# A change to a kernel

A Trainium2 kernel in raw Bass. Each change is traced through the code before it is run; then its result is given, and at the end why.

## The inputs

From the reference program:

~~~python
D_MODEL = 1024
BATCH = 1
SEQ = 1024
DEPTH = 1
DEC_BATCH = 8
DEC_SEQ = 4
PAST_LEN = 4096
PAGE_SIZE = 128
MIX_ATTN = D_MODEL // 2
N_HEADS = 8
HEAD_DIM = MIX_ATTN // N_HEADS
N_KV_HEADS = 2
GROUP = N_HEADS // N_KV_HEADS
CONV_CH = D_MODEL - MIX_ATTN
CONV_W = 31
CMP_BLOCK = 32
CMP_STRIDE = 16
CMP_HID = 2 * HEAD_DIM
SLC_BLOCK = 64
TOP_K = 16
WINDOW = 512
Q_BLOCK = 128
D_FF = 4 * D_MODEL
PLE_DIM = 256
Q_COLS = N_HEADS * HEAD_DIM
KV_COLS = 2 * N_KV_HEADS * HEAD_DIM
GATE_COLS = 3 * N_HEADS
CONV_COLS = 2 * CONV_CH
N_IN = Q_COLS + 3 * KV_COLS + GATE_COLS + CONV_COLS
EPS = 1e-6
NEG = -1e30
FORCE_BONUS = 1e4
kernel_name = "nsa_conformer_parallel_heads_step"
F32 = jnp.float32
~~~

The reference program's inputs, by name, type and shape:

~~~text
x_prompt: float32 [1, 1024, 1024]
x_sample: float32 [8, 4, 1024]
p_prompt: float32 [1, 1, 1024, 256]
p_sample: float32 [1, 8, 4, 256]
cache_cmp_kv: float32 [1, 320, 128, 2, 2, 64]
cache_slc_kv: float32 [1, 320, 128, 2, 2, 64]
cache_win_kv: float32 [1, 8, 512, 2, 2, 64]
state_conv: float32 [1, 8, 30, 512]
page_table: int32 [8, 32]
g_attn: float32 [1, 1024]
w_in: float32 [1, 1024, 2328]
w_cmp1: float32 [1, 2, 32, 64, 128]
w_cmp2: float32 [1, 2, 128, 64]
pe_cmp: float32 [1, 2, 32, 64]
conv_w: float32 [1, 31, 512]
conv_b: float32 [1, 512]
ln_conv_g: float32 [1, 512]
ln_conv_b: float32 [1, 512]
w_out: float32 [1, 1024, 1024]
g_mlp: float32 [1, 1024]
w_up: float32 [1, 1024, 4096]
w_down: float32 [1, 4096, 1024]
g_ple: float32 [1, 1024]
w_ple: float32 [1, 256, 1024]
w_ple_gate: float32 [1, 1024, 1024]
g_final: float32 [1024]
~~~

## The kernel

This version passes the check below. Parts that the changes do not touch are left out, as marked.

~~~python
from contextlib import ExitStack
import concourse.bass as bass
from concourse import mybir
ALU = mybir.AluOpType
ACT = mybir.ActivationFunctionType
AX_X = mybir.AxisListType.X
F32 = mybir.dt.float32
F32R = mybir.dt.float32r
I32 = mybir.dt.int32
ds = bass.ds
P = 128
D = 1024
KT = D // P
T = 1024
QB = T // P
B, NEW = 8, 4
SR = B * NEW
R = T + SR
# ... lines 19 to 21 left out
NPG = PAST // PAGE
N_POOL = 320
H, KVH, G, DH = 8, 2, 4, 64
PAIRS = H // KVH
KVC = 2 * KVH * DH
C, CW = 512, 31
CT = C // P
# ... lines 29 to 43 left out
def after(eng, sem, n):
    if isinstance(n, int) and n <= 0:
        return
    eng.wait_ge(sem, n)
# ... lines 48 to 52 left out
class Chip:
# ... lines 54 to 57 left out
    def at(self, name, shape, dtype, offset):
        return self.nc.alloc_sbuf_tensor_at(name, shape, dtype, offset=self.base + offset)
    def sem(self, name):
        s = self.nc.alloc_semaphore(name=name)
        self.sems.append(s)
        return s
# ... lines 64 to 67 left out
    def store(self, eng, out, in_):
        eng.dma_start(out, in_).then_inc(self.stored, 16)
# ... lines 70 to 72 left out
RSTD_OFF = 33 * K1
KCS_OFF = RSTD_OFF + 4352
VCS_OFF = KCS_OFF + 8 * K1
SMALL_OFF = VCS_OFF + 8 * K1
AREA = 58 * K1
def build_program(nc, a):
    with ExitStack() as ctx:
        c = Chip(nc, ctx)
        c.a = a
        small = [SMALL_OFF]
# ... lines 83 to 104 left out
        c.QB = keep("QB", [P, B, 32])
# ... lines 106 to 114 left out
class Weights:
    def __init__(self, c, name, off, raw_slots=1, nk=KT, split_off=None):
        self.c, self.nk, self.raw_slots = c, nk, raw_slots
        self.raw = [c.at(f"{name}_raw{s}", [P, nk, P], F32, off + 512 * nk * s) for s in range(raw_slots)]
# ... lines 119 to 126 left out
        self.free = c.sem(f"{name}_psum_free")
    def load(self, sp, t, s, parts):
        rs = s % self.raw_slots
        after(sp, self.lo_ready, t - self.raw_slots + 1)
        for index, src in parts:
            sp.dma_start(self.raw[rs][index], src).then_inc(self.loaded[rs], 16)
    def split_hi(self, act, t, s, n_parts, nk=None):
# ... lines 134 to 138 left out
        self.c.nc.scalar.activation(self.hi[s][:, 0:nk, :], self.raw[rs][:, 0:nk, :], ACT.Copy).then_inc(self.hi_ready, 1)
    def split_lo(self, pool, t, s, nk=None):
        nk = nk or self.nk
        after(pool, self.hi_ready, t + 1)
        self.c.nc.gpsimd.tensor_tensor(self.lo[s][:, 0:nk, :], self.raw[s % self.raw_slots][:, 0:nk, :],
                                       self.hi[s][:, 0:nk, :].bitcast(F32), ALU.subtract).then_inc(self.lo_ready, 1)
# ... lines 145 to 168 left out
VW, VS, VC, KC, KS, KW = range(4, 10)
TILES = [("b", 0), ("a", 0), ("kv", KC), ("b", 1), ("a", 1), ("kv", VC), ("b", 2), ("a", 2), ("kv", VS), ("b", 3), ("a", 3), ("kv", VW),
# ... lines 171 to 173 left out
NR = QB + 1
# ... lines 175 to 179 left out
NQD = NPG // 8
# ... lines 181 to 196 left out
def n_rows(r):
    return P if r < QB else SR
# ... lines 199 to 202 left out
def front(c):
# ... lines 204 to 206 left out
    c.V = c.at("V", [P, QB, 2, P], F32, B1_OFF)
    rowbuf = [c.at(f"rowbuf{s}", [P, 3 * KVC], F32, B1_OFF + 8192 + 3072 * s) for s in range(2)]
    c.Vn = c.at("Vn", [P, 2, P], F32, B1_OFF + 14336)
# ... lines 210 to 216 left out
    crow = c.at("crow", [SR, 2, C], F32, RSTD_OFF)
    gT = c.at("gT", [P, R], F32, RSTD_OFF)
    rs = c.at("ln_rs", [P, R], F32, RSTD_OFF)
    lsq = c.at("ln_sq", [P, CT, CH], F32, B1_OFF + 8192)
    x_rows = [c.at(f"x_rows{r}", [P, D], F32, PROJ_OFF + 4096 * r) for r in range(NR)]
    c.proj = c.at("proj", [P, 10, R], F32, PROJ_OFF)
    u = c.at("u", [P, CT, HIST + R], F32, U_OFF)
    us = c.at("us", [P, CT, B, HIST + NEW], F32, US_OFF)
    Ahi = c.at("Ahi", [P, KT, R], F32R, A_OFF)
    Alo = c.at("Alo", [P, KT, R], F32R, A_OFF + 33792)
    t_conv = c.at("t_conv", [CW, C], F32, W1_OFF)
# ... lines 228 to 233 left out
    s_prod = [c.at(f"sampled_prod{s}", [P, CT, B, NEW], F32, REST_OFF + 512 * s) for s in range(2)]
    peT = c.at("peT", [P, 32], F32, REST_OFF + 1024)
    ss = c.at("x_sums", [P, NR], F32, REST_OFF + 1152)
    x_rstd = c.at("x_rstd", [P, NR], F32, REST_OFF + 1216)
    warm = c.at("warm", [P, 1], F32, REST_OFF + 1280)
# ... lines 239 to 244 stand in the diff
    raw = [c.at(f"raw{s}", [P, 4, 8 * DH], F32, raw_at[s]) for s in range(4)]
    relaid = [c.at(f"relaid{s}", [P, 4, 8 * DH], F32, relaid_at[s]) for s in range(4)]
    NC = 16 * NPG // 2
    Xhi = [c.at(f"Xhi{s}", [P, 8, NC + 2], F32R, A_OFF + 8256 * s) for s in range(2)]
    Xlo = [c.at(f"Xlo{s}", [P, 8, NC + 2], F32R, A_OFF + 8256 * (2 + s)) for s in range(2)]
    hid = c.at("hid", [P, 2, NC], F32, WRAW_OFF)
    c.q = c.at("q_back", [P, PAIRS, R], F32, U_OFF)
# ... lines 252 to 254 left out
    q_dram = nc.dram_tensor("q_spill", [P, PAIRS * R], F32, kind="Internal").ap()
# ... lines 256 to 261 left out
    g_loaded, g_spread, g_kept, x_loaded = c.sem("g_loaded"), c.sem("g_spread"), c.sem("g_rows_kept"), [c.sem(f"x_rows_loaded{r}") for r in range(NR)]
# ... lines 263 to 265 left out
    read = [c.sem("bank_a_read"), c.sem("bank_b_read")]
    x_hi = c.sem("x_hi_ready")
    x_sent = [c.sem(f"x_sent{s}") for s in range(4)]
# ... lines 269 to 275 stand in the diff
    w1_late, w1_loaded, w1_hi, w1_lo, w2_loaded = c.sem("w1_late_loaded"), [c.sem("w1_loaded0"), c.sem("w1_loaded1")], c.sem("w1_hi"), c.sem("w1_lo"), c.sem("w2_loaded")
    raw_loaded = [[c.sem(f"raw_loaded_{queue}{s}") for s in range(4)] for queue in ("sp", "pool")]
    padded, pe_hi, pe_lo, bias_kept = c.sem("x_padded"), c.sem("pe_hi"), c.sem("pe_lo"), c.sem("bias_kept")
# ... lines 279 to 284 left out
    conv_taps = CT * CW
    cs_pages = a["cache_cmp_kv"].rearrange("o n (q e) c h d -> (o n) q (e c h d)", e=2)
    cp_pages = a["prompt_cmp"].rearrange("o b (n q e) c h d -> (o b n) q (e c h d)", e=2, q=DH)
    with (nc.psum_tensor("ps_p0", [P, NCH, 512], F32) as ps0, nc.psum_tensor("ps_p1", [P, NCH, 512], F32) as ps1,
          nc.psum_tensor("ps_a", [P, 512], F32) as ps_a, nc.psum_tensor("ps_b", [P, 512], F32) as ps_b, nc.Block() as block):
        ps = (ps0, ps1)
        small = (ps_a, ps_b)
        ps_x, ps_h, ps_o = (ps1[:, 0, :], ps1[:, 1, :]), (ps1[:, 2, :], ps0[:, 0, :]), (ps0[:, 1, :], ps0[:, 2, :])
        def u_ready(eng, r):
            t = TILES.index(("a", r))
            eng.wait_ge(free[t % 2], t // 2 + 1)
        def both_read(eng, name):
            for half in range(2):
                eng.wait_ge(read[half], aux(name) + 1)
        def load_quad(eng, engine_type, part, g):
            s = g % 4
            if g == 0:
                eng.wait_ge(rows_sent[0], sent_from(0, QB - 2))
                eng.wait_ge(rows_sent[1], sent_from(1, QB - 1))
            elif g == 1:
# ... lines 305 to 311 stand in the diff
            if g == 0:
                pages = [cp_pages[n:n + 1] for n in range(4 * part, 4 * part + 4)]
            else:
                b, q = (g - 1) // NQD, (g - 1) % NQD
                _, at = nc.values_load_multi_w_load_instructions(
                    c.pages[0:1, ds(b * NPG + (8 * q + 4 * part), 4)], engines=[engine_type], min_val=0, max_val=N_POOL - 1)
# ... lines 318 to 324 stand in the diff
                src = a["x_prompt"][0, P * r:P * r + P, :] if r < QB else a["x_sample"].rearrange("b t f -> (b t) f")
                sp.dma_start(x_rows[r][0:n_rows(r), :], src).then_inc(x_loaded[r], 16)
            def weights(t):
                kind, n = TILES[t]
                if kind == "q":
                    parts = [((slice(0, P), slice(0, KT), slice(DH * e, DH * e + DH)), w_in[:, :, DH * n + e * G * DH:DH * n + e * G * DH + DH]) for e in range(2)]
# ... lines 331 to 334 left out
            def store_rows(r):
                both_read(sp, f"rows{r}")
                for e, (name_p, name_s) in enumerate(kv_out):
                    src = rowbuf[r % 2][:, KVC * e:KVC * e + KVC]
                    if r < QB:
# ... lines 340 to 342 left out
                    elif e < 2:
                        sp.dma_start(a[name_s][0].rearrange("b t c h d -> (b t) (c h d)"), src[0:SR, :]).then_inc(rows_sent[r % 2], 16)
                    else:
                        for b in range(B):
                            sp.dma_start(a[name_s][0, b, WIN - NEW:WIN].rearrange("t c h d -> t (c h d)"),
                                         src[NEW * b:NEW * b + NEW, :]).then_inc(rows_sent[r % 2], 16)
            for r in X_BATCHES[0]:
                rows(r)
            weights(0)
            for r in X_BATCHES[1]:
                rows(r)
            weights(1)
            for r in X_BATCHES[2]:
                rows(r)
            for t in range(2, 16):
                weights(t)
# ... lines 359 to 391 stand in the diff
            sp.wait_ge(crow_sent, 32)
            sp.wait_ge(g_moved, 96)
            sp.wait_ge(c.q_back, 16)
        @block.gpsimd
        def _(pool):
# ... lines 397 to 406 left out
            nc.gpsimd.iota(t_i[0:DH, 12:16], pattern=[[1, PAIRS]], base=127 + 1 - 3, channel_multiplier=0).then_inc(made, 1)
            pool.wait_ge(made, 8)
            nc.gpsimd.iota(t_i[DH:P, 12:16], pattern=[[1, PAIRS]], base=127 + 5 - 3, channel_multiplier=0).then_inc(made, 1)
            pool.wait_ge(made, 9)
            nc.gpsimd.memset(u[:, :, 0:HIST], 0.0).then_inc(u_zero, 1)
            nc.gpsimd.memset(c.QB[:], 0.0).then_inc(zeroed, 1)
            pool.wait_ge(scaled, NR)
            nc.gpsimd.memset(c.Vn[:], 0.0).then_inc(zeroed, 1)
            nc.gpsimd.memset(c.VcP[:], 0.0).then_inc(zeroed, 1)
            pool.wait_ge(zeroed, 3)
            shape = [P, CT, B, NEW]
            y_s = c.y[:, :, T:R].rearrange("p k (b t) -> p k b t", t=NEW)
            def new_u(r):
                u_ready(pool, r)
                nc.gpsimd.tensor_copy(us[:, r, :, HIST:HIST + NEW], u[:, r, HIST + T:HIST + R].rearrange("p (b t) -> p b t", t=NEW)).then_inc(s_new, 1)
            def tap(k):
                if k == 0:
                    pool.wait_ge(s_new, CT)
                    both_read(pool, "state")
                    pool.wait_ge(masked, 10)
                else:
                    pool.wait_ge(s_added, k)
                w = c.conv_w[:, :, k:k + 1].rearrange("p k (o t) -> p k o t", o=1).to_broadcast(shape)
                nc.gpsimd.tensor_tensor(s_prod[k % 2][:], us[:, :, :, k:k + NEW], w, ALU.mult).then_inc(s_made, 1)
# ... lines 431 to 452 stand in the diff
                nc.gpsimd.memset(Xlo[s][:, :, 128:NC + 2].bitcast(F32), 0.0).then_inc(padded, 1)
            for g in range(4, 1 + NQD * B):
                load_quad(pool, mybir.EngineType.Pool, 1, g)
        @block.scalar
        def _(act):
# ... lines 458 to 461 left out
            for n, name in enumerate(("conv_b", "ln_conv_g", "ln_conv_b")):
                act.dma_start(t_rows[32 + n * CT:32 + (n + 1) * CT, :], a[name].rearrange("o (k p) -> (o k) p", p=P)).then_inc(loaded, 16)
# ... lines 464 to 470 left out
            def square(r):
                n = n_rows(r)
# ... lines 473 to 480 left out
            def high(r):
                n = n_rows(r)
                for half in range(2):
                    act.wait_ge(turned[half], aux(f"xn{r}") + 1)
                    nc.scalar.activation(Ahi[:, 4 * half:4 * half + 4, P * r:P * r + n], small[half][:, 0:4 * n].rearrange("p (k n) -> p k n", n=n),
                                         ACT.Copy).then_inc(x_hi, 1)
            def keep_x(r):
                n, m = n_rows(r), X_KEPT_ORDER.index(r)
                for half in range(2):
# ... lines 490 to 492 left out
                    else:
                        act.wait_ge(turned[half], aux(f"xT{r}") + 1)
                        src = small[half]
# ... lines 496 to 498 left out
                    i = nc.scalar.activation(x_out[slot][:, :, 0:n], src[:, 0:4 * n].rearrange("p (k n) -> p k n", n=n), ACT.Copy)
                    i.then_inc(x0_kept if m < 2 else read[half], 1)
                if m < 2:
                    act.wait_ge(x0_kept, 2 * m + 2)
                else:
                    both_read(act, f"xT{r}")
# ... lines 505 to 507 left out
            def keep_state():
                for s in range(2):
                    act.wait_ge(turned[s], aux("state") + 1)
                    nc.scalar.activation(us[:, :, 4 * s:4 * s + 4, 0:HIST], small[s][:, 0:480].rearrange("p (k b t) -> p k b t", k=CT, b=4),
                                         ACT.Copy).then_inc(read[s], 1)
            def keep_conv():
                for e in range(2):
                    act.wait_ge(turned[e], aux("conv") + 1)
                    nc.scalar.activation(crow[:, e, :], small[e][0:SR, :], ACT.Copy).then_inc(read[e], 1)
# ... lines 517 to 527 stand in the diff
                src = ps[t % 2][:, :, 0:CH]
                if kind == "b":
                    nc.scalar.activation(three(u[:, n, HIST:HIST + R]), src, ACT.Sigmoid).then_inc(free[t % 2], 1)
                elif kind == "kv":
                    nc.scalar.activation(three(c.proj[:, n, :]), src, ACT.Copy).then_inc(free[t % 2], 1)
# ... lines 533 to 539 stand in the diff
                    act.wait_ge(ln_scaled, NCH)
                    t = 2 * SILU_UNITS.index(n) + k // 2
                    nc.scalar.activation(c.y[:, t, :], c.y[:, t, :], ACT.Silu, bias=c.conv_v[:, 2, t:t + 1],
                                         scale=c.conv_v[:, 1, t:t + 1]).then_inc(ln_done, 1)
            def hi(n):
                for k, g in enumerate(quads_of(n)):
# ... lines 546 to 551 left out
                    nc.scalar.activation(Xhi[n % 2][:, :, 64 * k:64 * k + 64], ps_x[v % 2].rearrange("p (n j) -> p j n", j=8), ACT.Copy).then_inc(hi_ready, 1)
                    silu(n, k)
            def pe_high(cc):
                act.wait_ge(padded, 2 * cc + 1)
                act.wait_ge(masked, 11)
                nc.scalar.activation(Xhi[cc][:, :, 128:130].rearrange("p j x -> p x j"), peT[:, 16 * cc:16 * cc + 16].rearrange("p (x j) -> p x j", j=8),
                                     ACT.Copy).then_inc(pe_hi, 1)
# ... lines 559 to 561 left out
            for half in range(2):
                nc.scalar.activation(g_rows[:, 512 * half:512 * half + 512], small[half][:], ACT.Copy).then_inc(g_kept, 1)
# ... lines 564 to 581 left out
            for t in range(2, NT):
# ... lines 583 to 593 left out
                if t == 8:
                    both_read(act, "state")
                    for s in range(4):
                        act.wait_ge(x_sent[s], 16 * (5 if s < 2 else 4))
                    act.dma_start(w1raw[0][:], a["w_cmp1"][0, 0].rearrange("(j e) d n -> (e d) j n", e=2)).then_inc(w1_loaded[0], 16)
                if t == 10:
# ... lines 600 to 605 stand in the diff
                        nc.scalar.activation(c.KnT[:, e, :], c.proj[:, KS + e, T:R], ACT.Copy)
                if t == 18:
                    act.wait_ge(zeroed, 1)
                    act.wait_ge(free[1], 9)
                    act.wait_ge(free[0], 9)
                    for e in range(KVH):
                        for g in range(G):
                            h = G * e + g
                            i = nc.scalar.activation(c.QB[DH * e:DH * e + DH, :, NEW * h:NEW * h + NEW],
# ... lines 615 to 624 stand in the diff
                    epilogue(t)
            pe_high(1)
            def gelu(n):
                b = UNITS[n][0]
# ... lines 629 to 633 left out
                if b is None:
                    nc.scalar.activation(c.pe_bias[:, cc:cc + 1], ps_h[n % 2][:, 128:129], ACT.Copy).then_inc(bias_kept, 1)
# ... lines 636 to 646 left out
            for n in range(NU):
                if n:
                    hi(n)
                if n == 1:
                    act.wait_ge(w1_late, 16)
                    nc.scalar.activation(w1hi[1][:, 8:16, :], w1raw[1][:, 8:16, :], ACT.Copy).then_inc(w1_hi, 1)
# ... lines 653 to 657 left out
        def _(pe):
# ... lines 659 to 669 left out
            def begin(half, name):
                pe.wait_ge(read[half], aux(name))
            def side(name):
# ... lines 673 to 699 left out
                else:
                    n = n_rows(r)
                    pe.wait_ge(free[1], 7)
                    pe.wait_ge(free[0], 7)
# ... lines 704 to 715 left out
            def turn(n, part):
                quads = quads_of(n)
                half = len(quads) // 2
                for k in range(half * part, half * part + half):
# ... lines 720 to 724 left out
                    elif v == 0:
                        pe.wait_ge(free[1], 9)
# ... lines 727 to 731 left out
            for half in range(2):
                nc.tensor.matmul(small[half][:], c.ones[0:1, :], g_row[:, 512 * half:512 * half + 512], start=True, stop=True).then_inc(g_spread, 1)
# ... lines 734 to 761 left out
            for t in range(2, NT):
                pe.wait_ge(W.lo_ready, t + 1)
                pe.wait_ge(free[t % 2], t // 2)
# ... lines 765 to 776 left out
            def layer1(n, part):
                cc = head_of(n, 0) // 2
                w = NC
                if part == 0 and n == 0:
                    pe.wait_ge(hi_ready, 2)
                    pe.wait_ge(pe_hi, 1)
                    pe.wait_ge(w1_lo, 1)
                elif part == 0:
# ... lines 785 to 787 left out
                    if n == 1:
                        pe.wait_ge(pe_lo, 2)
                        pe.wait_ge(w1_lo, 2)
                        pe.wait_ge(free[0], 10)
                elif n == 1:
                    pe.wait_ge(w1_lo, 3)
                kinds = ((w1hi, Xhi), (w1hi, Xlo), (w1lo, Xhi))
                js = range(8 * part, 8 * part + 8)
# ... lines 796 to 809 left out
            def layer2(n):
# ... lines 811 to 814 left out
                elif n == 0:
                    pe.wait_ge(w2_loaded, 32)
                    pe.wait_ge(free[0], 10)
# ... lines 818 to 831 left out
            def norm(n):
# ... lines 833 to 838 left out
                elif 1 <= j <= NCH and step == 0:
                    pe.wait_ge(ln_added, 2 * j)
                    if j == 1:
                        pe.wait_ge(read[1], aux("rows8") + 1)
# ... lines 843 to 845 left out
            for n in range(NU):
# ... lines 847 to 853 left out
                if n == 1:
                    pe.wait_ge(free[0], 10)
# ... lines 856 to 866 left out
        def _(dve):
# ... lines 868 to 879 left out
            def constants():
# ... lines 881 to 883 left out
                V_.tensor_copy(c.conv_w[:], ps1[:, 2, 64:64 + CT * 32].rearrange("p (k w) -> p k w", w=32)[:, :, 0:CW]).then_inc(masked, 1)
                V_.tensor_copy(peT[:], ps1[:, 2, 192:224]).then_inc(masked, 1)
            def variance(r):
                x = x_rstd[0:n_rows(r), r:r + 1]
                dve.wait_ge(squared, r + 1)
                V_.tensor_scalar(x, ss[0:n_rows(r), r:r + 1], 1.0 / D, EPS, ALU.mult, ALU.add).then_inc(x_var, 1)
# ... lines 890 to 900 left out
            def low(r):
                n = n_rows(r)
                for half in range(2):
                    dve.wait_ge(x_hi, 2 * r + half + 1)
                    x = (slice(0, P), slice(4 * half, 4 * half + 4), slice(P * r, P * r + n))
                    V_.tensor_tensor(Alo[x], small[half][:, 0:4 * n].rearrange("p (k n) -> p k n", n=n), Ahi[x].bitcast(F32),
                                     ALU.subtract).then_inc(read[half], 1)
# ... lines 908 to 910 left out
            def tap():
                ks = [k for k in range(CT) if ready[0] > k and done[k] < CW]
                if not ks:
                    return
                k = min(ks, key=lambda k: (-1 if last[k] is None else last[k], k))
                n = done[k]
                y, x, w = c.y[:, k, 0:T], u[:, k, n:n + T], c.conv_w[:, k, n:n + 1]
                if n == 0:
                    if k == 0:
                        dve.wait_ge(u_zero, 1)
                    u_ready(dve, k)
                    dve.wait_ge(masked, 10)
                    i = V_.tensor_scalar(y, x, w, c.conv_v[:, 0, k:k + 1], ALU.mult, ALU.add)
                else:
                    dve.wait_ge(conv_step, last[k] + 1)
                    i = V_.scalar_tensor_tensor(out=y, in0=x, scalar=w, in1=y, op0=ALU.mult, op1=ALU.add)
                i.then_inc(conv_step, 1)
                last[k] = steps[0]
                steps[0] += 1
                done[k] += 1
            ready = [0]
            def gated(t):
                n = TILES[t][1]
                dve.wait_ge(free[(t - 1) % 2], (t - 1) // 2 + 1)
                dve.wait_ge(W.done, t + 1)
                x = three(u[:, n, HIST:HIST + R])
                V_.tensor_tensor(x, ps[t % 2][:, :, 0:CH], x, ALU.mult).then_inc(free[t % 2], 1)
                ready[0] = n + 1
            def weights_low(t):
                dve.wait_ge(W.hi_ready, t + 1)
                V_.tensor_tensor(W.lo[t % 2][:], W.raw[0][:], W.hi[t % 2][:].bitcast(F32), ALU.subtract).then_inc(W.lo_ready, 1)
# ... lines 942 to 954 left out
            for t in range(1, NT):
                if t > 1:
                    tap()
                if t + 1 < NT:
                    weights_low(t + 1)
                for m in range(0 if t == 1 else 6 if TILES[t][0] == "a" else 7):
                    tap()
                if TILES[t][0] == "a":
                    gated(t)
                if t == 12:
                    dve.wait_ge(w1_hi, 1)
                    V_.tensor_tensor(w1lo[0][:], w1raw[0][:], w1hi[0][:].bitcast(F32), ALU.subtract).then_inc(w1_lo, 1)
            while steps[0] < conv_taps:
                tap()
            def lo(n, k):
                v = turns_before(n) + k
                dve.wait_ge(hi_ready, v + 1)
                x = (slice(0, P), slice(0, 8), slice(64 * k, 64 * k + 64))
                V_.tensor_tensor(Xlo[n % 2][x], ps_x[v % 2].rearrange("p (n j) -> p j n", j=8), Xhi[n % 2][x].bitcast(F32), ALU.subtract).then_inc(lo_ready, 1)
# ... lines 974 to 984 stand in the diff
                elif g > 4:
                    dve.wait_ge(pages_turned, 4 + NQD * 4 * ((g - 5) // NQD) + 3 * NQD + (g - 5) % NQD + 1)
                for i in range(4):
                    x = V_.tensor_copy(relaid[s][:, i, :].rearrange("p (m e d) -> p m e d", e=2, d=DH),
                                       raw[s][:, i, :].rearrange("p (e m d) -> p m e d", e=2, d=DH))
                x.then_inc(relaid_ready, 1)
            def keep(n):
                b, ch = UNITS[n]
                dve.wait_ge(l2_done, n + 1)
                head = slice(DH * (ch % 2), DH * (ch % 2) + DH)
# ... lines 995 to 1001 left out
                else:
                    V_.tensor_copy(c.VcS[:, :, b, head], ps_o[n % 2][:, 0:2 * DH].rearrange("p (f d) -> p f d", d=DH)).then_inc(l2_kept, 1)
            def norm(n):
                j, step = divmod(n - FIRST_NORM, 3)
                if 0 <= j < NCH:
# ... lines 1007 to 1011 left out
                    if step == 0:
                        if j:
                            dve.wait_ge(ln_var, j)
                        else:
                            dve.wait_ge(s_added, CW)
# ... lines 1017 to 1023 stand in the diff
                        V_.scalar_tensor_tensor(out=c.y[:, :, part], in0=ps_a[:, 0:CH].rearrange("p (o n) -> p o n", o=1).to_broadcast([P, CT, CH]),
                                                scalar=-1.0 / C, in1=c.y[:, :, part], op0=ALU.mult, op1=ALU.add).then_inc(ln_centred, 1)
                    else:
# ... lines 1027 to 1031 left out
            def norm_scale(n, k):
                if n not in SCALE_UNITS or k % 2 == 0:
                    return
                j = SCALE_UNITS.index(n)
# ... lines 1036 to 1039 left out
                else:
                    dve.wait_ge(ln_stat, NCH + 2 + j)
                    V_.tensor_tensor(c.y[:, :, part], c.y[:, :, part], rs[:, part].rearrange("p (o n) -> p o n", o=1).to_broadcast([P, CT, CH]),
                                     ALU.mult).then_inc(ln_scaled, 1)
# ... lines 1044 to 1053 stand in the diff
                dve.wait_ge(padded, 2 * cc + 2)
                dve.wait_ge(pe_hi, cc + 1)
                x = (slice(0, P), slice(0, 8), slice(128, 130))
                V_.tensor_tensor(Xlo[cc][x].rearrange("p j x -> p x j"), peT[:, 16 * cc:16 * cc + 16].rearrange("p (x j) -> p x j", j=8),
                                 Xhi[cc][x].rearrange("p j x -> p x j").bitcast(F32), ALU.subtract).then_inc(pe_lo, 1)
            relay(2)
            for n in range(NU):
                b, ch = UNITS[n]
                for k, g in enumerate(quads_of(n)):
# ... lines 1063 to 1066 left out
                    elif ch == 3 and b + 1 < B and k % 2 == 1:
                        relay(g + NQD - 1)
                        relay(g + NQD)
                    norm_scale(n, k)
                if n == 1:
                    value_weights_low(1)
                if n == 2:
                    dve.wait_ge(turned[0], aux("gate") + 1)
                    dve.wait_ge(g_moved, 48)
                    V_.tensor_copy(c.gate_p[:].rearrange("p q g -> p (q g)"), ps_a[:, 0:24 * QB]).then_inc(gate_kept, 1)
# ... lines 1077 to 1081 left out
class NextNorm:
    def __init__(self, c, name, gain, x_ready, sq, before=0):
        self.c, self.gain, self.sq = c, gain, sq
        self.x_ready, self.before = x_ready, before
# ... lines 1086 to 1099 left out
    def dve(self, dve, j, s):
        c, nc = self.c, self.c.nc
        after(dve, self.hi, j + 1)
        nc.vector.scalar_tensor_tensor(out=c.Alo2[:, ds(j, 1), :].rearrange("p o r -> p (o r)"), in0=c.xT[:, ds(j, 1), :].rearrange("p o r -> p (o r)"),
                                       scalar=c.gains[:, self.gain, ds(j, 1)],
                                       in1=c.Ahi2[:, ds(j, 1), :].rearrange("p o r -> p (o r)").bitcast(F32), op0=ALU.mult, op1=ALU.subtract).then_inc(self.lo, 1)
# ... lines 1106 to 1165 left out
GRP, ROWS = 4, 32
# ... lines 1167 to 1178 left out
RAW_PLACE = (AREA + 8192, RAW_OFF, HIY_OFF, HIY_OFF + 8192, AREA)
def attend(c, ps):
    nc, a = c.nc, c.a
    S = [c.at(f"S{i}", [P, KVH, width_of(i)], F32, S_OFF + 2 * S_PLACE[i]) for i in range(QB)]
# ... lines 1183 to 1190 left out
    raw = [c.at(f"s_raw{s}", [P, 8, 256], F32, RAW_PLACE[s]) for s in range(5)]
# ... lines 1192 to 1239 left out
        at = branch_columns(i)
# ... lines 1241 to 1258 left out
    def quad_at(st, after_start):
        return next((z for z in range(NZ) if START[z] + after_start == st), None)
# ... lines 1261 to 1267 left out
    for st in range(NS):
# ... lines 1269 to 1317 left out
    raw_loaded = [c.sem(f"s_raw_loaded{s}") for s in range(5)]
# ... lines 1319 to 1324 left out
    def page(h, bb, j):
        return raw[h % 5][:, 4 * (bb % 2) + j, :]
    def on_sp(sp):
        for h in range(2 * NZ):
# ... lines 1329 to 1331 left out
            for bb in (2 * (h % 2), 2 * (h % 2) + 1):
                b = GRP * group_of(z) + bb
                if place(z) == 0:
                    sp.dma_start(raw[h % 5][:, 4 * (bb % 2):4 * (bb % 2) + 4, :], win[b]).then_inc(raw_loaded[h % 5], 16)
                else:
                    _, pages = nc.values_load_multi_w_load_instructions(
                        c.pages[0:1, ds(b * NPG + 4 * (place(z) - 1), 4)], engines=[mybir.EngineType.SP], min_val=0, max_val=N_POOL - 1)
                    for j in range(4):
                        sp.dma_start(page(h, bb, j), cache[ds(pages[j], 1)].rearrange("o t f -> (o t) f")).then_inc(raw_loaded[h % 5], 16)
    def on_pool(pool):
# ... lines 1342 to 1354 left out
        nc.gpsimd.iota(t_seq[:], pattern=[[1, B], [0, NEW]], base=0, channel_multiplier=0, **f).then_inc(iotas, 1)
        nc.gpsimd.iota(t_tok[:], pattern=[[0, B], [1, NEW]], base=0, channel_multiplier=0, **f).then_inc(iotas, 1)
# ... lines 1357 to 1392 left out
    def on_pe(pe):
# ... lines 1394 to 1406 left out
        def qk(n, ch):
# ... lines 1408 to 1410 left out
            for br, k0, w in CHUNKS[n][ch]:
                for e in range(KVH):
                    rows = slice(DH * e, DH * e + DH)
# ... lines 1414 to 1427 left out
        def pv(k):
# ... lines 1429 to 1432 left out
            for j, (br, kb, _) in enumerate(BLOCKS[n][b0:b0 + 2]):
                for e in range(KVH):
                    rows = slice(DH * e, DH * e + DH)
# ... lines 1436 to 1440 left out
        def first_scores(gr):
            s = score_banks(("f", gr))
            for bb in range(GRP):
                b = GRP * gr + bb
                rows = slice(ROWS * bb, ROWS * bb + ROWS)
# ... lines 1446 to 1453 left out
        def turn_keys(z, half):
            h = 2 * z + half
            pe.wait_ge(raw_loaded[h % 5], arrived(h))
# ... lines 1457 to 1481 left out
        def quad_values(z):
# ... lines 1483 to 1489 left out
            for j in range(4):
                for bb in range(GRP):
                    rows = slice(ROWS * bb, ROWS * bb + ROWS)
                    mm = nc.tensor.matmul(ps[rows, 0:P], PTq[:, j, rows], page(2 * z + bb // 2, bb, j)[:, P:2 * P],
                                          start=(j == 0), stop=(j == 3 and not more))
            for j, v in enumerate(more):
                for bb in range(GRP):
                    rows = slice(ROWS * bb, ROWS * bb + ROWS)
# ... lines 1498 to 1541 left out
    def on_act(act):
# ... lines 1543 to 1557 left out
        def keep(k):
            w = 2 * P * len(BLOCKS[groups[k][0]][groups[k][1]:groups[k][1] + 2])
            nc.scalar.activation(PTs[k % 4][:, 0:w], bank(("p", k))[:, 0:w], ACT.Copy).then_inc(kept[0], 1)
        def keep_keys(z, bb):
            nc.scalar.activation(KT_[bb][:], bank(("k", z, bb)), ACT.Copy).then_inc(kept[0], 1)
        def keep_weights(z):
            nc.scalar.activation(PTq[:].rearrange("p j r -> p (j r)"), bank(("q", z)), ACT.Copy).then_inc(kept[0], 1)
            if place(z) < 2:
                w = P * (3 if place(z) == 0 else 1)
                nc.scalar.activation(PTn[:].rearrange("p j r -> p (j r)")[:, 0:w], bank(("n", z))[:, 0:w], ACT.Copy).then_inc(kept[0], 1)
        def keep_o(n):
            g, i = UNITS[n]
            act.wait_ge(pv_done, n + 1)
            nc.scalar.activation(c.mixA[:, g, P * i:P * i + P], ps_O[:, 0:P], ACT.Copy).then_inc(o_kept, 1)
        def quad_exps(z):
            act.wait_ge(max_ready, z + 1)
            slope = c.row_slope[:, 0:1]
            shift = nm[:, z % 2:z % 2 + 1]
            if place(z) < 2:
                e = 1 - place(z)
                x = Snew[:, e, 0:SR]
                nc.scalar.activation(x, x, ACT.Exp, bias=shift, scale=slope, accum_out=part_sum[:, z % 2, 1:2]).then_inc(sx_done, 1)
            else:
                nc.scalar.activation(alpha[:, z % 2:z % 2 + 1], mx[:, place(z) - 1:place(z)], ACT.Exp, bias=shift, scale=slope).then_inc(sx_done, 1)
            nc.scalar.activation(Ss[z % 2][:], Ss[z % 2][:], ACT.Exp, bias=shift, scale=slope, accum_out=part_sum[:, z % 2, 0:1]).then_inc(sx_done, 1)
# ... lines 1583 to 1586 left out
        for n in range(NU):
            for j, share in enumerate(with_step(n)):
# ... lines 1589 to 1591 left out
                        keep(k)
                z = quad_at(st, 1)
                if z is not None:
                    keep_keys(z, 2)
# ... lines 1596 to 1609 stand in the diff
                    nc.scalar.activation(Pc[:], Pc[:], ACT.Exp, bias=nm[:, 2:3], scale=c.row_slope[:, 0:1], accum_out=csum[:, 0:1]).then_inc(cmp_exp, 1)
                z = quad_at(st, 0)
                if z is not None:
                    keep_keys(z, 0)
                k = y_high_at(st)
                if k is not None:
                    if k == 0:
                        act.wait_ge(t_done, turn_no["o", NZ - 2] + 1)
                    nc.scalar.activation(c.y_hi[:, k, :], c.y[:, k, :], ACT.Copy).then_inc(c.mix_hi, 1)
# ... lines 1619 to 1622 left out
        for g in range(PAIRS):
            if g == PAIRS - 1:
                keep_o(NU - 1)
                act.wait_ge(o_kept, NU)
            nc.scalar.activation(c.mix_hi_part[:, g, :], c.mixA[:, g, :], ACT.Copy).then_inc(c.mix_hi, 1)
    def on_dve(dve):
        V_ = nc.vector
# ... lines 1630 to 1693 left out
        def first_scores(gr):
            s = 2 * (score_no["f", gr] % 2)
            dve.wait_ge(qk_done, score_no["f", gr] + 1)
            V_.tensor_tensor_reduce(Snew[:, 0, 0:SR], ps_S[:, s, 256:256 + SR], Dn[:, gr, :], 1.0, -3e38, ALU.add, ALU.max, mx[:, 0:1]).then_inc(score_read, 1)
            V_.tensor_tensor_reduce(Snew[:, 1, 0:SR], ps_S[:, s, 256 + SR:256 + 2 * SR], Dn[:, gr, :], 1.0, -3e38, ALU.add, ALU.max, mx[:, 9:10]).then_inc(score_read, 1)
# ... lines 1699 to 1767 left out
        for n in range(NU):
            for j, share in enumerate(with_step(n)):
# ... lines 1770 to 1807 left out
                if k is not None:
                    dve.wait_ge(c.mix_hi, k + 1)
                    V_.tensor_tensor(c.y_lo[:, k, :], c.y[:, k, :], c.y_hi[:, k, :].bitcast(F32), ALU.subtract).then_inc(c.mix_lo, 1)
        for g in range(PAIRS):
            dve.wait_ge(c.mix_hi, CT + g + 1)
            V_.tensor_tensor(c.mix_lo_part[:, g, :], c.mixA[:, g, :], c.mix_hi_part[:, g, :].bitcast(F32), ALU.subtract).then_inc(c.mix_lo, 1)
# ... lines 1814 to 1821 left out
HID_OFF = AREA
# ... lines 1823 to 1858 left out
def out_projection(c, ps):
# ... lines 1860 to 1872 left out
    zeroed = c.sem("zeroed")
# ... lines 1874 to 1936 left out
    W, before = c.W_mlp, c.W_out
# ... lines 1938 to 1970 left out
    half = (slice(0, P), slice(0, 4))
# ... lines 1972 to 2092 left out
def embedding(c, ps):
# ... lines 2094 to 2101 left out
    rows = [c.at(f"y_rows{s}", [P, D], F32, HID_OFF + (0, 4096, 42240, 46336)[s]) for s in range(4)]
    rs = c.at("y_rs", [P, NR], F32, HID_OFF + 31232)
    W, before, ssq, sq = c.W_ple, c.W_mlp, c.rstd, c.sq
# ... lines 2105 to 2115 left out
        part = USES[n][0]
# ... lines 2117 to 2288 left out
        V_ = nc.vector
# ... lines 2290 to 2361 left out
~~~

## The check

Each version is built for the chip and then run in the instruction-level simulator with its race detector on. The run must end, and the outputs must be finite and agree with the reference within bounds. A version can fail by a data race, a semaphore race, a deadlock, NaN or inf, wrong values, a read of memory that it has not written, or a refusal by the build. The simulator fills memory that was never written with NaN and refuses most reads of bytes that still belong to an earlier tile. The race detector takes semaphore waits and drains, with what follows from them, as order. Queue order serves between TensorE's matmuls and transposes, except in the row-tile case below; on another engine it does not order a compute instruction's write after an earlier compute instruction's read, whatever the distance. It also counts as data races, when nothing orders them, two engines on one PSUM bank and 32-partition quadrant, reads included; two matmuls from different row tiles of one tiling mode into one bank and quadrant; and two Pool instructions in which different Q7 cores both read or both write the same 16 partitions, the cores being counted from each operand's start partition. A wait on an engine's compute instruction covers its earlier compute instructions. Most reads of SBUF or PSUM bytes last written under another tensor's name are refused, padding included.

## Change 1, to the kernel above

~~~diff
--- before.py
+++ after.py
@@ -239,6 +239,7 @@
     g_row = c.at("g_row", [1, D], F32, W1_OFF + 7296 + 4096)
     w1hi = [c.at("w1hi0", [P, 16, P], F32R, W1_OFF), c.at("w1hi1", [P, 16, P], F32R, A_OFF + 33792 + 16 * K1)]
     w1lo = [c.at("w1lo0", [P, 16, P], F32R, W1_OFF + 8 * K1), c.at("w1lo1", [P, 16, P], F32R, A_OFF + 33792 + 24 * K1)]
+    w1early = c.at("w1_early", [P, 8, P], F32, RSTD_OFF)
     w1raw = [c.at("w1raw0", [P, 16, P], F32, W1_OFF + 8 * K1), c.at("w1raw1", [P, 16, P], F32, A_OFF + 33792 + 24 * K1)]
     raw_at = (proj_at(VW), proj_at(VW) + 8 * K1, U_OFF, U_OFF + 8 * K1)
     relaid_at = (A_OFF + 33792, A_OFF + 33792 + 8 * K1, PROJ_OFF, PROJ_OFF + 8 * K1)
@@ -269,7 +270,7 @@
     free = [c.sem("bank0_free"), c.sem("bank1_free")]
     conv_step = c.sem("conv_step")
     u_zero, s_new, s_made, s_added = c.sem("u_zeroed"), c.sem("sampled_u_ready"), c.sem("sampled_tap_made"), c.sem("sampled_tap_added")
-    crow_sent, v_kept = c.sem("crow_sent"), c.sem("v_rows_kept")
+    crow_sent = c.sem("crow_sent")
     rows_sent = [c.sem(f"rows_sent{s}") for s in range(2)]
     zeroed, qb_ready, gate_kept, g_moved = c.sem("sampled_zeroed"), c.sem("qb_ready"), c.sem("gate_kept"), c.sem("gates_moved")
     alo_read, q_out, c.q_back = c.sem("a_lo_read"), c.sem("q_spilled"), c.sem("q_back")
@@ -305,7 +306,6 @@
                 eng.wait_ge(turned[1], aux("rows8") + 1)
             elif g == 2:
                 eng.wait_ge(conv_step, conv_taps)
-                eng.wait_ge(s_added, CW)
                 eng.wait_ge(turned[1], aux("conv") + 1)
             elif g >= 4:
                 eng.wait_ge(relaid_ready, g - 3)
@@ -318,7 +318,7 @@
                 pages = [cs_pages[ds(page, 1)] for page in at]
             for n, page in enumerate(pages):
                 half, i = n % 2, 2 * part + n // 2
-                eng.dma_start(raw[s][DH * half:DH * half + DH, i, :], page.rearrange("o q f -> (o q) f")).then_inc(raw_loaded[0 if g < 2 else part][s], 16)
+                eng.dma_start(raw[s][DH * half:DH * half + DH, i, :], page.rearrange("o q f -> (o q) f")).then_inc(raw_loaded[0 if g < 4 else part][s], 16)
         @block.sync
         def _(sp):
             def rows(r):
@@ -359,33 +359,42 @@
             both_read(sp, "conv")
             sp.dma_start(a["prompt_conv"][0, 0], crow[SR - HIST:SR, 0, :]).then_inc(crow_sent, 16)
             sp.dma_start(a["sample_conv"][0, :, HIST - NEW:HIST, :], crow[:, 1, :]).then_inc(crow_sent, 16)
+            def spill_q(g):
+                t = TILES.index(("q", g))
+                sp.wait_ge(free[t % 2], t // 2 + 1)
+                sp.dma_start(q_dram[:, R * g:R * g + R], c.proj[:, g, :]).then_inc(q_out, 16)
             weights(16)
             for r in range(3):
                 store_rows(r)
+            spill_q(0)
             weights(17)
             for r in range(3, 6):
                 store_rows(r)
+            spill_q(1)
             weights(18)
             for r in range(6, 8):
                 store_rows(r)
+            spill_q(2)
             sp.wait_ge(pages_loaded, 16)
             for g in (1, 0):
                 for part in range(2):
                     load_quad(sp, mybir.EngineType.SP, part, g)
             store_rows(8)
-            sp.wait_ge(free[0], 9)
-            sp.wait_ge(free[1], 9)
-            sp.dma_start(q_dram, c.proj[:, 0:PAIRS, :].rearrange("p g r -> p (g r)")).then_inc(q_out, 16)
-            load_quad(sp, mybir.EngineType.SP, 0, 2)
-            load_quad(sp, mybir.EngineType.SP, 0, 3)
+            spill_q(3)
+            for g in (2, 3):
+                for part in range(2):
+                    load_quad(sp, mybir.EngineType.SP, part, g)
+            load_quad(sp, mybir.EngineType.SP, 0, 4)
             sp.wait_ge(free[0], 10)
             for e in range(3):
                 sp.dma_start(g_dram[e].rearrange("g (b h t) -> h (g b) t", h=H, t=NEW),
                              gT[H * e:H * e + H, T:R].rearrange("h (b t) -> h b t", t=NEW)).then_inc(g_moved, 16)
+            for g in (5, 6):
+                load_quad(sp, mybir.EngineType.SP, 0, g)
             sp.wait_ge(g_moved, 48)
             for e in range(3):
                 sp.dma_start(c.gate_s[:, :, e], g_dram[e].rearrange("g p -> p g"), allow_slow_non_contiguous=True).then_inc(g_moved, 16)
-            for g in range(4, 1 + NQD * B):
+            for g in range(7, 1 + NQD * B):
                 load_quad(sp, mybir.EngineType.SP, 0, g)
             sp.wait_ge(relaid_ready, NQD * B)
             sp.dma_start(c.q[:].rearrange("p g r -> p (g r)"), q_dram).then_inc(c.q_back, 16)
@@ -431,22 +440,11 @@
                 pool.wait_ge(s_made, k + 1)
                 other = y_s if k else c.conv_v[:, 0, :].rearrange("p (k o t) -> p k o t", o=1, t=1).to_broadcast(shape)
                 nc.gpsimd.tensor_tensor(y_s, s_prod[k % 2][:], other, ALU.add).then_inc(s_added, 1)
-            def rows_v(r):
-                both_read(pool, f"rows{r}")
-                out = c.V[:, r, :, :] if r < QB else c.Vn[0:SR, :, :]
-                nc.gpsimd.tensor_copy(out, rowbuf[r % 2][0:n_rows(r), 256:768].rearrange("p (e f) -> p e f", e=2)[:, :, P:2 * P]).then_inc(v_kept, 1)
             for r in range(CT):
                 new_u(r)
-            for k in range(12):
+            for k in range(CW):
                 tap(k)
-            for r in range(NR):
-                rows_v(r)
-                for k in range(12 + 2 * r, 14 + 2 * r):
-                    tap(k)
-            tap(CW - 1)
             pool.wait_ge(pages_loaded, 16)
-            for g in range(2, 4):
-                load_quad(pool, mybir.EngineType.Pool, 1, g)
             pool.wait_ge(W.done, NT)
             for s in range(2):
                 nc.gpsimd.memset(Xhi[s][:, :, 128:NC + 2].bitcast(F32), 0.0).then_inc(padded, 1)
@@ -517,11 +515,14 @@
             def keep_rows(r):
                 n = n_rows(r)
                 if r >= 2:
-                    act.wait_ge(v_kept, r - 1)
                     act.wait_ge(rows_sent[r % 2], sent_from(r % 2, r - 2))
+                if r == QB:
+                    act.wait_ge(zeroed, 3)
                 for half, (o, w) in enumerate(((0, 512), (512, 256))):
                     act.wait_ge(turned[half], aux(f"rows{r}") + 1)
-                    nc.scalar.activation(rowbuf[r % 2][0:n, o:o + w], small[half][0:n, 0:w], ACT.Copy).then_inc(read[half], 1)
+                    values = c.V[:, r, half, :] if r < QB else c.Vn[0:SR, half, :]
+                    nc.scalar.activation(rowbuf[r % 2][0:n, o:o + w], small[half][0:n, 0:w], ACT.Copy)
+                    nc.scalar.activation(values, small[half][0:n, w - P:w], ACT.Copy).then_inc(read[half], 1)
             def epilogue(t):
                 kind, n = TILES[t]
                 act.wait_ge(W.done, t + 1)
@@ -533,7 +534,7 @@
                 elif kind == "q":
                     nc.scalar.activation(three(c.proj[:, n, :]), src, ACT.Copy, scale=c.qscale[:, n:n + 1]).then_inc(free[t % 2], 1)
                 elif kind == "gate":
-                    act.wait_ge(crow_sent, 32)
+                    act.wait_ge(w1_lo, 2)
                     nc.scalar.activation(three(gT[0:3 * H, :]), ps[t % 2][0:3 * H, :, 0:CH], ACT.Sigmoid).then_inc(free[t % 2], 1)
             def silu(n, k):
                 if n in SILU_UNITS and k % 2 == 1:
@@ -600,6 +601,8 @@
                     act.wait_ge(w1_loaded[0], 16)
                     nc.scalar.activation(w1hi[0][:], w1raw[0][:], ACT.Copy).then_inc(w1_hi, 1)
                 if t == 14:
+                    act.wait_ge(crow_sent, 32)
+                    act.dma_start(w1early[:], a["w_cmp1"][0, 1, 0:16].rearrange("(j e) d n -> (e d) j n", e=2)).then_inc(w1_loaded[1], 16)
                     act.wait_ge(free[0], 7)
                     act.wait_ge(free[1], 7)
                     for e in range(2):
@@ -615,10 +618,9 @@
                                                      c.proj[DH * e:DH * e + DH, g, T:R].rearrange("p (b t) -> p b t", t=NEW), ACT.Copy)
                     i.then_inc(qb_ready, 1)
                     act.wait_ge(alo_read, 1)
-                    act.dma_start(w1raw[1][:, 0:8, :], a["w_cmp1"][0, 1, 0:16].rearrange("(j e) d n -> (e d) j n", e=2)).then_inc(w1_loaded[1], 16)
                     act.dma_start(w1raw[1][:, 8:16, :], a["w_cmp1"][0, 1, 16:32].rearrange("(j e) d n -> (e d) j n", e=2)).then_inc(w1_late, 16)
                     act.wait_ge(w1_loaded[1], 16)
-                    nc.scalar.activation(w1hi[1][:, 0:8, :], w1raw[1][:, 0:8, :], ACT.Copy).then_inc(w1_hi, 1)
+                    nc.scalar.activation(w1hi[1][:, 0:8, :], w1early[:], ACT.Copy).then_inc(w1_hi, 1)
                     hi(0)
                     pe_high(0)
                 if TILES[t][0] != "a":
@@ -974,11 +976,11 @@
             def relay(g):
                 s = g % 4
                 for part in range(2):
-                    after(dve, raw_loaded[part][s], 64 * (g // 4 + 1) + (64 - 128 * part if s < 2 else 0))
+                    after(dve, raw_loaded[part][s], 64 * (g // 4 + 1) + 64 - 128 * part)
                 if g == 0:
                     dve.wait_ge(alo_read, 1)
                 elif g == 2:
-                    dve.wait_ge(q_out, 16)
+                    dve.wait_ge(q_out, 16 * PAIRS)
                     dve.wait_ge(qb_ready, 1)
                 elif g == 4:
                     dve.wait_ge(pages_turned, 4)
@@ -1017,7 +1019,6 @@
                             dve.wait_ge(conv_step, conv_taps)
                             dve.wait_ge(rows_sent[0], sent_from(0, QB))
                             dve.wait_ge(rows_sent[1], sent_from(1, QB))
-                            dve.wait_ge(v_kept, NR)
                         added(c.y[:, :, part], 2 * j + 1)
                     elif step == 1:
                         dve.wait_ge(ln_summed, j + 1)
@@ -1044,10 +1045,11 @@
             def value_weights_low(half):
                 dve.wait_ge(w1_hi, 2 + half)
                 js = slice(8 * half, 8 * half + 8)
-                V_.tensor_tensor(w1lo[1][:, js, :], w1raw[1][:, js, :], w1hi[1][:, js, :].bitcast(F32), ALU.subtract).then_inc(w1_lo, 1)
+                raw = (w1early[:], w1raw[1][:, js, :])[half]
+                V_.tensor_tensor(w1lo[1][:, js, :], raw, w1hi[1][:, js, :].bitcast(F32), ALU.subtract).then_inc(w1_lo, 1)
             relay(0)
+            value_weights_low(0)
             relay(1)
-            value_weights_low(0)
             lo(0, 0)
             lo(0, 1)
             for cc in range(2):
@@ -1596,14 +1598,14 @@
                 z = weighed_at(st)
                 if z is not None:
                     keep_weights(z)
+                z = quad_at(st, 2)
+                if z is not None:
+                    quad_exps(z)
                 for m, ch in late:
                     exps(m, ch)
                 if j == 0 and n:
                     keep_o(n - 1)
                 late = [(n + 2, ch) for ch in share]
-                z = quad_at(st, 2)
-                if z is not None:
-                    quad_exps(z)
                 gr = chosen_at(st, 1)
                 if gr is not None:
                     act.wait_ge(cmp_ready, gr + 1)
~~~

### Trace

**Step 1. Hunks in order.**
- H1: adds `w1early`, [P,8,P] F32, at RSTD_OFF.
- H2: drops semaphore `v_kept`.
- H3: `load_quad` g == 2 loses `s_added, CW`.
- H4: `raw_loaded[0 if g < 4 else part]`.
- H5: SP spills q in four DMAs, loads both parts of quads 2 and 3, and moves quads 4 to 6 around the gate DMAs.
- H6: Pool drops `rows_v` and its loads of quads 2 and 3, and runs the taps in one loop.
- H7: `keep_rows` writes `c.V` and `c.Vn` from PSUM on ScalarE.
- H8: the gate epilogue waits `w1_lo, 2` instead of `crow_sent, 32`.
- H9, H10: the early half of the value weights loads at t == 14; `w1hi[1]` reads `w1early`.
- H11: relay counts, and `q_out, 16 * PAIRS`.
- H12: norm drops `v_kept, NR`.
- H13: `value_weights_low(0)` reads `w1early` and moves before `relay(1)`.
- H14: `quad_exps` moves earlier in attend.

**Step 2. Does `w1early` fit, and who owns its bytes?** 8·128·4 = 4096 B, in the 4352 B before KCS_OFF. `crow` has 4096 B there, `gT` and `rs` 4224 B each. The DMA follows `act.wait_ge(crow_sent, 32)`, so `crow` has been read. The readers are the ScalarE copy after `w1_loaded[1], 16` and VectorE after `w1_hi, 2`. The gate write of `gT` waits `w1_lo, 2`, which is the increment of `value_weights_low(0)` (the first was at t == 12). Both reads are ordered, and under the right name.

**Step 3. Does that gate wait close a cycle?** ScalarE at t == 18 performs the `w1_hi` copy, `hi(0)` and `pe_high(0)` before `epilogue(18)`. VectorE runs `relay(0)` and then `value_weights_low(0)`. `relay(0)` needs quad 0, whose waits are `rows_sent` for rows 6 and 7; SP issues quad 1 first, on turned rows8. None needs free[0] = 10. Quads 2, 3 and 4 on SP precede its `free[0], 10`; quad 4 needs `relaid_ready` 1 and the others need nothing from the gate. Quad 6 needs `relaid_ready` 3, from `relay(2)`, which stands before the unit loop and its `g_moved, 48`. No cycle in these lines.

**Step 4. Can `crow_sent, 32` at t == 14 hang?** SP sends `crow` after `weights(15)` and `both_read(sp, "conv")`. `weights(15)` needs `lo_ready` 15, the low half of tile 14. The place of `keep_conv` in ScalarE's loop is left out; a hang would need it after t == 14. The printed lines do not show that.

**Step 5. Relay counts.** Quads 0 to 3 put 8·16 = 128 on `raw_loaded[0][s]`; later ones put 64 on each queue's semaphore. The waits are 128 and 0 for g = 3, 192 and 64 for g = 4, and 64·9 + 64 = 640 and 512 for g = 32. Loaded at g = 32: 128 + 8·64 = 640 and 8·64 = 512. They agree. A reload waits `relaid_ready`, so different loads do not mix in one count.

**Step 6. q spill.** Each `spill_q(g)` waits the epilogue of its own tile. `relay(2)` overwrites PROJ_OFF only after 64 and `qb_ready`. The read back follows `relaid_ready` 32, hence also `q_out` 64. `spill_q(0)` stands after `weights(16)`, and the epilogue of the first q tile does not need weights 17 on any printed line. Ordered.

**Step 7. `keep_rows`.** The old columns were 384:512 and 640:768 of the row. The new ones are `w - P:w`: 384:512 of half 0, and 128:256 of half 1, which is 640:768. The two copies are ScalarE instructions reading PSUM, and `read[half]` rides on the second, whose wait covers the first. `Vn` follows `zeroed, 3`. V is 8·2·128·4 = 8192 B and ends where `rowbuf0` starts. With Pool no longer a reader of `rowbuf`, `rows_sent` suffices for its reuse. In norm, `lsq` at B1_OFF + 8192 is still covered by `rows_sent`.

**Step 8. The removed `s_added` wait: what did it order?** `raw_at[2]` is U_OFF and `raw_at[3]` is U_OFF + 8 KiB, 8192 B each, so 16384 B. `u` is 4·(30+1056)·4 = 17376 B. Pool reads `u` in `new_u(r)`: `us[...] <- u[:, r, HIST + T:HIST + R]`. For r = 0 that is bytes 4216 to 4344 of `u`, inside raw[2]; for r = 1, 8560 to 8688, inside raw[3]. The SP DMA of quad 2 writes the bytes in raw[2]. Its own waits are now `conv_step, 124` and turned[1] of "conv".

**Step 9. Does another chain carry `new_u` to SP?**
- `conv_step`: VectorE's taps wait on `u_zero`, `u_ready`, `masked` and `conv_step`. The Pool increment of `u_zero` comes before `new_u`.
- `zeroed, 3`, reached through `keep_rows(8)` and `store_rows(8)`: those memsets also come before `new_u`.
- `s_new` is awaited, in print, only by Pool's `tap(0)`. `s_added` is awaited outside Pool only in VectorE's norm, which SP does not wait for before quad 2.
- `v_kept`, which made ScalarE's `keep_rows(2)` wait for a Pool instruction after `new_u`, has gone. `rows_sent` no longer carries Pool's progress.
- `padded`, awaited in `pe_high(0)`, lies after all taps and would cover the read.

**Step 10. Could `padded` reach SP before quad 2?** SP waits free[1] 9 in `spill_q(3)` and rows8 read in `store_rows(8)`; `free[0], 10` comes after quad 2. Epilogue 17 precedes the t == 18 block. As for `keep_rows(8)`: in the old code Pool's `rows_v(8)` waited `both_read(pool, "rows8")` before the `padded` memsets, and ScalarE waited `padded` in `pe_high(0)`. The old code ended, so `keep_rows(8)` stands before `pe_high(0)` on ScalarE; no hunk moves it. The chain through `padded` is therefore too late.

**Step 11. Could the "conv" transposes carry it?** If the PE waited `s_new` before them, turned[1] would cover the read. Those PE lines are left out; `crow` needs `u` values that VectorE makes, and no printed line makes the PE wait for Pool. Nor do SP's queue or elapsed time give order: Pool's copy and an SP-issued DMA belong to different engines, ordered only through semaphores.

**Step 12. Remaining places.** `value_weights_low(0)` writes `w1lo[1]` rows 0 to 7 after `relay(0)` waited `alo_read`; the late DMA fills rows 8 to 15 only. `hid`, `us` and `s_prod` are outside raw[2] and raw[3] as far as printed offsets tell. In attend, `quad_exps(z)` waits `max_ready`; VectorE's order in that step is left out, so nothing is concluded.

**Step 13. Weighing.** Counts, values and space hold. The fault expected is unordered access to `u`: Pool's `new_u` read against the SP write of raw[2] and raw[3]. In time they lie far apart, so values should be right, but the detector judges order. A left-out PE wait on `s_new` is the main way it could be closed. The forecast is a data race.

Verdict before the run: it fails with a data race (chance of passing: 32 in 100).

### Result

The version failed with a data race.

~~~text
RaceCondition: Single-core race (core 0)
WRITE(raw2_127) without proper synchronization with prior op READ(u_96) which is Pool instruction #19, but this WRITE is only synchronized with Pool instructions through #18. The current op is SDMA packets on HWDGE queue of SP (qSPDynamicHW) engines 0,1,2,3,4,5,6,7,8,9,10,11,12,13,14,15 (#103 on engine 0).
Prior Instruction I-2352 :  PL TensorCopy wait:S[bank1_free]>=1 out=[dt.float32@us_97_set+30:[[1088, 128], [34, 8], [1, 4]]] in=[dt.float32@u_96_set+1054:[[4344, 128], [1, 32]]]  update:S[sampled_u_ready]++1
Current Instruction I-503 :  SP DMACopy out=[dt.float32@raw2_127_set+1024:[[2048, 64], [1, 512]], R64[SP_bcreg0_lo:SP_bcreg0_hi]] in=[dt.float32@in_cache_cmp_kv_dram_set:R[SP_tmp_501][[512, 64], [1, 512]], R64[SP_bcreg0_lo:SP_bcreg0_hi]] queue=qSPDynamicHW mode=Copy oob_is_err=True cce_op=AluOpType.bypass single_packet=False ant_dge_precooked=False  update:S[raw_loaded_sp2]+=16
~~~

## Trying a fix

Steps 8 and 9 found this: Pool instruction #19 is `new_u(0)` reading `u` from element 1054, and the SP copy at `raw2` element 1024 is quad 2, part 1. Waiting `s_new` for `CT` restores the order without waiting for every tap; quad 3 follows it on SP.

~~~diff
--- before.py
+++ after.py
@@ -307,4 +307,5 @@
             elif g == 2:
                 eng.wait_ge(conv_step, conv_taps)
+                eng.wait_ge(s_new, CT)
                 eng.wait_ge(turned[1], aux("conv") + 1)
             elif g >= 4:
~~~

All four `new_u` copies increment `s_new`, so the count of 4 covers every Pool read of `u` before SP writes quads 2 and 3. Those copies need only the gated tiles and earlier Pool work, so no cycle should arise, and no later increment disturbs the count. The remaining risk is a second fault that the first one hid, chiefly the moved `quad_exps`, whose VectorE partner is left out. A pass is more likely than not. Chance of passing: 77 in 100.

The patched version passed the check.

The run confirms that the wait on `s_new` closes the race, with no second fault behind it; the patched version was not run on a chip. It cures the fault and gives up no part of the change. The `quad_exps` move was not tested alone. No other printed place needs mending.

## Why change 1 failed

The rule comes from the check's text: an access on another engine is ordered only by semaphore waits or drains and what follows from them. Before the change `eng.wait_ge(s_added, CW)` covered `new_u` on both queues, and part 1 of quads 2 and 3 was issued by Pool itself.

On a chip the order is missing as well: the Trainium skill's architecture overview says engines synchronize only through semaphores. Whether the late DMA would ever overtake the early copy is not run.

The trace in hindsight. Steps 8 and 9 decided it, and both hold. Step 8 lists the reads for r = 0 and 1; r = 2, at bytes 12904 to 13032, also falls in raw[3], while r = 3, from 17248, lies beyond 16384.

Step 11 rested on left-out PE lines; the message settles that no PE wait carries the order. Step 4's doubt about `crow_sent` is settled too, because SP reached quad 2, and the patched version ran to its end. Step 12 left the order in attend open on unseen VectorE lines; the patched version passed with that move.

To carry over. When a wait is dropped from a load that reuses another tensor's bytes, list every engine that read or wrote the old bytes and find a surviving chain of semaphore waits or drains from each last access. Here the sums' semaphore `s_added` had also been guarding the earlier `new_u` copies, and the removed `v_kept` was another link to them.
